# A change to a kernel

A Trainium2 kernel in Tile. Each change is traced through the code before it is run; then its result is given, and at the end why.

## The inputs

From the reference program:

~~~python
D_MODEL = 1024
BATCH = 1
SEQ = 512
DEPTH = 2
N_MIXERS = 2
N_GLA = (DEPTH + 1) // 2
N_MLA = DEPTH // 2
EPS = 1e-6
GLA_HEADS = 4
GLA_DK = D_MODEL // 2 // GLA_HEADS
GLA_DV = D_MODEL // GLA_HEADS
GLA_GATE_RANK = 16
GLA_TAU = 16.0
GLA_CHUNK = 64
MLA_HEADS = 8
MLA_NOPE = 128
MLA_ROPE = 64
MLA_VDIM = 128
MLA_Q_RANK = 384
MLA_KV_RANK = 256
ROPE_THETA = 10000.0
Q_BLOCK = 128
D_FF = -(-8 * D_MODEL // (3 * 256)) * 256
kernel_name = "hybrid_gla_mla_adaln_trunk"
_drawn_inputs = setup_inputs
def setup_inputs(seed: int = 0) -> dict:
    key = jax.random.key(seed)
    ks = jax.random.split(key, 24)
    D = D_MODEL
    f32 = jnp.float32
    def w(k, shape, fan_in):
        return jax.random.normal(k, shape, f32) * (fan_in ** -0.5)
    def gain(k, shape):
        return 1.0 + 0.02 * jax.random.normal(k, shape, f32)
    x = jax.random.normal(ks[0], (BATCH, SEQ, D), f32)
    c = jax.random.normal(ks[1], (BATCH, D), f32)
    offsets = jax.random.randint(ks[2], (BATCH, 1), 0, 4096, dtype=jnp.int32)
    positions = offsets + jnp.arange(SEQ, dtype=jnp.int32)[None, :]
    gla_in = 2 * GLA_HEADS * GLA_DK + 2 * GLA_HEADS * GLA_DV + GLA_GATE_RANK
    mla_in = MLA_Q_RANK + MLA_KV_RANK + MLA_ROPE
    return {
        "x": x,
        "c": c,
        "positions": positions,
        "ada_w": w(ks[3], (DEPTH, D, 6 * D), D),
        "ada_b": 0.02 * jax.random.normal(ks[4], (DEPTH, 6 * D), f32),
        "norm_mix": gain(ks[5], (DEPTH, D)),
        "norm_ffn": gain(ks[6], (DEPTH, D)),
        "gla_w_in": w(ks[7], (N_GLA, D, gla_in), D),
        "gla_w_gate": w(ks[8], (N_GLA, GLA_GATE_RANK, GLA_HEADS * GLA_DK), GLA_GATE_RANK),
        "gla_b_gate": 0.1 * jax.random.normal(ks[9], (N_GLA, GLA_HEADS * GLA_DK), f32),
        "gla_g_out": gain(ks[10], (N_GLA, GLA_DV)),
        "gla_w_out": w(ks[11], (N_GLA, GLA_HEADS * GLA_DV, D), GLA_HEADS * GLA_DV),
        "mla_w_in": w(ks[12], (N_MLA, D, mla_in), D),
        "mla_g_q": gain(ks[13], (N_MLA, MLA_Q_RANK)),
        "mla_w_q_up": w(ks[14], (N_MLA, MLA_Q_RANK, MLA_HEADS * (MLA_NOPE + MLA_ROPE)), MLA_Q_RANK),
        "mla_g_kv": gain(ks[15], (N_MLA, MLA_KV_RANK)),
        "mla_w_kv_up": w(ks[16], (N_MLA, MLA_KV_RANK, MLA_HEADS * (MLA_NOPE + MLA_VDIM)), MLA_KV_RANK),
        "mla_w_out": w(ks[17], (N_MLA, MLA_HEADS * MLA_VDIM, D), MLA_HEADS * MLA_VDIM),
        "ffn_w_in": w(ks[18], (DEPTH, D, 2 * D_FF), D),
        "ffn_w_out": w(ks[19], (DEPTH, D_FF, D), D_FF),
        "final_norm": gain(ks[20], (D,)),
    }
def setup_inputs(seed=0):
    import zlib
    import numpy as np
    out = dict(_drawn_inputs(seed))
    spreads = {}
    factors = {'norm_mix': 3.167,
     'norm_ffn': 3.002,
     'gla_g_out': 5.271,
     'mla_g_q': 8.0,
     'mla_g_kv': 8.0,
     'final_norm': 2.957}
    for name, (base, spread) in spreads.items():
        noise = np.random.default_rng([zlib.crc32(name.encode()), seed]).standard_normal(out[name].shape)
        drawn = base * np.exp(spread * noise) if base else spread * noise
        out[name] = __import__('jax').numpy.asarray(drawn.astype(out[name].dtype))
    for name, factor in factors.items():
        out[name] = (out[name] * factor).astype(out[name].dtype)
    return out
~~~

## The kernel

This version passes the check below.

~~~python
from contextlib import ExitStack
import numpy as np
import concourse.bass as bass
import concourse.tile as tile
from concourse import mybir
from concourse._compat import with_exitstack
F32 = mybir.dt.float32
F32R = mybir.dt.float32r
BF16 = mybir.dt.bfloat16
I32 = mybir.dt.int32
AF = mybir.ActivationFunctionType
ALU = mybir.AluOpType
AX = mybir.AxisListType
PSUM = bass.MemoryType.PSUM
P = 128
D = 1024
S = 512
KD = D // P
NT = S // P
EPS = 1e-6
H = 4
DK = 128
DV = 256
RANK = 16
TAU = 16.0
MH = 8
NOPE = 128
ROPE = 64
VD = 128
QR = 384
KVR = 256
DFF = 2816
NFF = DFF // P
FF_CHUNKS = ((0, 8), (8, 15), (15, 22))
LEVELS = (1, 2, 4, 8, 16, 32, 64)
C_ADAB = 0
C_NMIX = 96
C_NFFN = 112
C_FIN = 128
C_GOUT = 136
C_BG = 138
C_GQ = 142
C_GKV = 145
C_FREQ = 147
NC_COL = 148
K_ID = 0
K_CAUS = 128
NK_COL = 256
MAGIC = 12582912.0
TWO_PI = 6.283185307179586476925286766559
def _parts(bits, n):
    v, out = TWO_PI, []
    for i in range(n):
        if i == n - 1:
            out.append(float(np.float32(v)))
            break
        e = int(np.floor(np.log2(abs(v)))) + 1
        q = 2.0 ** (e - bits)
        p = np.floor(v / q) * q
        out.append(float(p))
        v -= p
    return out
@with_exitstack
def trunk(ctx: ExitStack, tc: tile.TileContext, t: dict, out: bass.AP):
    nc = tc.nc
    cst = ctx.enter_context(tc.tile_pool(name="cst", bufs=1))
    wp = ctx.enter_context(tc.tile_pool(name="wp", bufs=3))
    ap_ = ctx.enter_context(tc.tile_pool(name="ada", bufs=2))
    ring = ctx.enter_context(tc.tile_pool(name="ring", bufs=1))
    sm = ctx.enter_context(tc.tile_pool(name="sm", bufs=4))
    att = ctx.enter_context(tc.tile_pool(name="att", bufs=2))
    psm = ctx.enter_context(tc.tile_pool(name="psm", bufs=4, space=PSUM))
    psa = ctx.enter_context(tc.tile_pool(name="psa", bufs=4, space=PSUM))
    NRING = 54
    def R(name, dt=F32, cols=S):
        return ring.tile([P, cols], dt, tag="ring", name=name, bufs=NRING)
    def bank(name):
        return psm.tile([P, S], F32, tag="mm", name=name)
    def abank(name):
        return psa.tile([P, S], F32, tag="aux", name=name)
    cols = cst.tile([P, NC_COL], F32, name="cols")
    kc = cst.tile([P, NK_COL], F32, name="kc")
    lm = cst.tile([P, 7 * 64], I32, name="lm")
    cact = cst.tile([P, D], F32, name="cact")
    x = [cst.tile([P, S], F32, name=f"x{k}") for k in range(KD)]
    ident = kc[:, K_ID:K_ID + P]
    ones = cst.tile([P, 1], F32, name="ones")
    nc.vector.memset(ones, 1.0)
    identr = cst.tile([P, P], F32R, name="identr")
    causr = cst.tile([P, P], F32R, name="causr")
    nc.scalar.dma_start(out=cact, in_=t["c"].to_broadcast([P, D]))
    nc.scalar.dma_start(out=cols, in_=t["cols"])
    nc.scalar.dma_start(out=kc, in_=t["kc"])
    nc.scalar.dma_start(out=lm, in_=t["lm"])
    for k in range(KD):
        nc.sync.dma_start(out=x[k], in_=t["x"][k])
    nc.scalar.activation(out=cact, in_=cact, func=AF.Silu)
    nc.vector.tensor_copy(out=identr, in_=ident)
    nc.vector.tensor_copy(out=causr, in_=kc[:, K_CAUS:K_CAUS + P])
    mod = [[cst.tile([P, KD], F32, name=f"mod{l}_{g}") for g in range(6)] for l in range(2)]
    def ada(l, g, k):
        n = g * KD + k
        w = ap_.tile([P, D], F32, tag="adaw", name="adaw")
        nc.sync.dma_start(out=w, in_=t["ada"][l * 48 + n])
        junk = ap_.tile([P, D], BF16, tag="junk", name="junk", bufs=1)
        m = mod[l][g][:, k:k + 1]
        acc = sm.tile([P, 1], F32, tag="adac", name="adac")
        nc.vector.scalar_tensor_tensor(out=junk, in0=w, scalar=1.0, in1=cact,
                                       op0=ALU.mult, op1=ALU.mult, accum_out=acc)
        nc.vector.tensor_tensor(out=m, in0=acc, in1=cols[:, C_ADAB + l * 48 + n:C_ADAB + l * 48 + n + 1],
                                op=ALU.add)
    gs_t = [[cst.tile([P, KD], F32, name=f"gs{l}_{j}") for j in range(2)] for l in range(2)]
    def gain(l, j, k):
        base = (C_NMIX if j == 0 else C_NFFN) + l * KD + k
        nc.vector.scalar_tensor_tensor(out=gs_t[l][j][:, k:k + 1], in0=mod[l][1 + 3 * j][:, k:k + 1],
                                       scalar=1.0, in1=cols[:, base:base + 1],
                                       op0=ALU.add, op1=ALU.mult)
    last = {}
    def wunit(src, n=1024, home=None):
        raw = wp.tile([P, 1024], F32, tag="raw", name="raw")
        nc.sync.dma_start(out=raw[:, :n], in_=src)
        if home is None:
            wh = wp.tile([P, 1024], F32R, tag="wh", name="wh")
            wl = wp.tile([P, 1024], F32R, tag="wl", name="wl")
        else:
            wh, wl = home
        nc.scalar.copy(out=wh[:, :n], in_=raw[:, :n])
        ins = nc.vector.tensor_tensor(out=wl[:, :n], in0=raw[:, :n], in1=wh[:, :n].bitcast(F32), op=ALU.subtract)
        last["w"] = ins.ins
        return wh, wl
    def mm3(ps, a, b, start, stop):
        (ah, al), (bh, bl) = a, b
        nc.tensor.matmul(ps, lhsT=ah, rhs=bh, start=start, stop=False)
        nc.tensor.matmul(ps, lhsT=ah, rhs=bl, start=False, stop=False)
        nc.tensor.matmul(ps, lhsT=al, rhs=bh, start=False, stop=stop)
    def sl(pair, *idx):
        return pair[0][idx], pair[1][idx]
    FULL = slice(0, S)
    HALVES = (slice(0, S // 2), slice(S // 2, S))
    def proj(ps, w, rhs, wk0=0, c=FULL):
        n = len(rhs)
        for k in range(n):
            wc = slice((wk0 + k) * P, (wk0 + k + 1) * P)
            mm3(ps[:, c], sl(w, slice(None), wc), sl(rhs[k], slice(None), c), k == 0, k == n - 1)
    def split(src, name, hi_scale=None):
        hi = R(name + "h", F32R)
        lo = R(name + "l", F32R)
        nc.scalar.copy(out=hi, in_=src)
        nc.vector.tensor_tensor(out=lo, in0=src, in1=hi.bitcast(F32), op=ALU.subtract)
        return hi, lo
    def rsqrt_small(y, v, n):
        y0 = sm.tile([P, n], I32, tag="rs_y", name="rs_y")
        nc.vector.tensor_scalar(out=y0, in0=v.bitcast(I32), scalar1=-0.5, scalar2=float(0x5F3759DF),
                                op0=ALU.mult, op1=ALU.add)
        cur = y0.bitcast(F32)
        for it in range(3):
            a = sm.tile([P, n], F32, tag="rs_a", name="rs_a")
            b = sm.tile([P, n], F32, tag="rs_b", name="rs_b")
            nc.vector.tensor_tensor(out=a, in0=cur, in1=cur, op=ALU.mult)
            nc.vector.scalar_tensor_tensor(out=b, in0=a, scalar=-0.5, in1=v, op0=ALU.mult, op1=ALU.mult)
            o = y if it == 2 else sm.tile([P, n], F32, tag="rs_o", name="rs_o")
            ins = nc.vector.scalar_tensor_tensor(out=o, in0=b, scalar=1.5, in1=cur, op0=ALU.add, op1=ALU.mult)
            cur = o
        last["rs"] = ins.ins
    def rstd_stats(acc, width, name, c=FULL):
        n = (c.stop - c.start) // P
        with tc.high_priority():
            st = abank(name + "_st")
            for i in range(n):
                nc.tensor.matmul(st[:, i:i + 1], lhsT=acc[:, c.start + i * P:c.start + (i + 1) * P], rhs=ones,
                                 start=(i == 0), stop=(i == n - 1))
            v = sm.tile([P, n], F32, tag="rs_v", name="rs_v")
            nc.vector.tensor_scalar(out=v, in0=st[:, :n], scalar1=1.0 / width, scalar2=EPS,
                                    op0=ALU.mult, op1=ALU.add)
            y = sm.tile([P, n], F32, tag="rs_f", name="rs_f")
            rsqrt_small(y, v, n)
        return y
    def rstd_spread(y, r, name, c=FULL):
        n = (c.stop - c.start) // P
        with tc.high_priority():
            bc = abank(name + "_bc")
            for i in range(n):
                nc.tensor.matmul(bc[:, i * P:(i + 1) * P], lhsT=y[:, i:i + 1].to_broadcast([P, P]), rhs=ident,
                                 start=(i == 0), stop=(i == n - 1))
            nc.scalar.copy(out=r[:, c], in_=bc[:, :n * P])
    def rstd_bcast(acc, width, name):
        r = R(name + "_r")
        rstd_spread(rstd_stats(acc, width, name), r, name)
        return r
    class SumSq:
        def __init__(self):
            self.acc = R("acc")
            self.begun = set()
        def add(self, src, c=FULL):
            if all(i in self.begun for i in range(c.start, c.stop, P)):
                sq = R("sq")
                nc.scalar.activation(out=sq[:, c], in_=src, func=AF.Square)
                nc.vector.tensor_tensor(out=self.acc[:, c], in0=self.acc[:, c], in1=sq[:, c], op=ALU.add)
            else:
                nc.scalar.activation(out=self.acc[:, c], in_=src, func=AF.Square)
                self.begun |= set(range(c.start, c.stop, P))
    def modulated(hk, k, l, j, rstd, c=FULL):
        hi, lo = hk
        u = R("u")
        nc.vector.scalar_tensor_tensor(out=u[:, c], in0=x[k][:, c], scalar=gs_t[l][j][:, k:k + 1], in1=rstd[:, c],
                                       op0=ALU.mult, op1=ALU.mult)
        sh = mod[l][3 * j][:, k:k + 1]
        nc.scalar.activation(out=hi[:, c], in_=u[:, c], func=AF.Identity, bias=sh)
        nc.vector.scalar_tensor_tensor(out=lo[:, c], in0=u[:, c], scalar=sh, in1=hi[:, c].bitcast(F32),
                                       op0=ALU.add, op1=ALU.subtract)
    def h_tiles():
        return [(R("hh", F32R), R("hl", F32R)) for _ in range(KD)]
    def residual(ps, k, l, j, ss, c=FULL):
        ins = nc.vector.scalar_tensor_tensor(out=x[k][:, c], in0=ps[:, c], scalar=mod[l][2 + 3 * j][:, k:k + 1],
                                             in1=x[k][:, c], op0=ALU.mult, op1=ALU.add)
        if ss is not None:
            ss.add(x[k][:, c], c)
        return ins
    def att_tiles():
        return (att.tile([P, 1664], F32R, tag="ah", name="ah"), att.tile([P, 1664], F32R, tag="al", name="al"))
    def att_split(dst, view, src, pview=lambda a: a):
        hi, lo = view(dst[0]), view(dst[1])
        nc.scalar.copy(out=hi, in_=pview(src))
        nc.vector.tensor_tensor(out=lo, in0=pview(src), in1=hi.bitcast(F32), op=ALU.subtract)
    NH = 3
    def out_proj(src, rhs, l, j, nk=KD):
        for n in range(KD):
            w = wunit(src[n], nk * P)
            ps = bank("op")
            proj(ps, w, rhs)
            residual(ps, n, l, j, None)
    def boundary(src, rhs, l, j, nk, name, also=None, grp=None, gl_=None, gj=None, take=None):
        ss = SumSq()
        A, B = HALVES
        nf = KD - NH
        for n in range(nf):
            w = wunit(src[n], nk * P)
            ps = bank("op")
            proj(ps, w, rhs)
            ins = residual(ps, n, l, j, ss)
            if also is not None:
                with tc.issue_after(ins.ins):
                    also(n)
                    if n >= 2:
                        also(n + 3)
        gw = []
        if grp is not None:
            gw = [wunit(grp[u], home=att_tiles()) for u in range(2)]
        ws = [wunit(src[n], nk * P) for n in range(nf, KD)]
        rstd = R("rstd")
        h = h_tiles() if grp is not None else None
        def half(n, c, cut_=None):
            ps = bank("op") if c is A else abank("op")
            for k in range(nk):
                wc = slice(k * P, (k + 1) * P)
                mm3(ps[:, c], sl(ws[n - nf], slice(None), wc), sl(rhs[k], slice(None), c), k == 0, k == nk - 1)
                if cut_ is not None and k == 2:
                    cut_()
            residual(ps, n, l, j, ss, c)
        def group(c, ps, ks):
            for k in ks:
                modulated(h[k], k, gl_, gj, rstd, c)
                for i in range(4):
                    wc = slice((k % 2) * S + i * P, (k % 2) * S + (i + 1) * P)
                    mm3(ps[i][:, c], sl(gw[k // 2], slice(None), wc), sl(h[k], slice(None), c),
                        k == 0, k == KD - 1)
        with tc.manual_schedule(engines={mybir.EngineType.PE}):
            for n in range(nf, KD):
                half(n, A)
            half(nf, B)
            ya = rstd_stats(ss.acc, D, name, A)
            half(nf + 1, B)
            half(nf + 2, B, lambda: rstd_spread(ya, rstd, name, A))
            if grp is None:
                yb = rstd_stats(ss.acc, D, name, B)
                rstd_spread(yb, rstd, name, B)
                return rstd
            with tc.issue_after(last["rs"]):
                gw += [wunit(grp[u]) for u in range(2, 4)]
                pa = [bank("fg") for _ in range(4)]
                group(A, pa, range(0, 2))
                yb = rstd_stats(ss.acc, D, name, B)
                group(A, pa, range(2, 6))
                rstd_spread(yb, rstd, name, B)
                group(A, pa, range(6, 8))
                pb = [abank("fg") for _ in range(4)]
                group(B, pb, range(0, 8))
            take(A, pa)
            take(B, pb)
        return h
    ss = SumSq()
    for k in range(KD):
        ss.add(x[k])
    rstd = rstd_bcast(ss.acc, D, "n0")
    h = h_tiles()
    pko = [bank(f"ko{i}") for i in range(4)] + [abank(f"ko{i}") for i in range(4, 6)]
    for k in range(KD):
        ada(0, 1, k)
        ada(0, 0, k)
        gain(0, 0, k)
        w = wunit(t["gla_ko"][k], 6 * P)
        modulated(h[k], k, 0, 0, rstd)
        for i in range(6):
            mm3(pko[i], sl(w, slice(None), slice(i * P, (i + 1) * P)), h[k], k == 0, k == KD - 1)
    wg = R("wg")
    nc.sync.dma_start(out=wg[:RANK], in_=t["wg"])
    wgh, wgl = R("wgh", F32R), R("wgl", F32R)
    nc.scalar.copy(out=wgh[:RANK], in_=wg[:RANK])
    nc.vector.tensor_tensor(out=wgl[:RANK], in0=wg[:RANK], in1=wgh[:RANK].bitcast(F32), op=ALU.subtract)
    gh, gl = R("glrh", F32R), R("glrl", F32R)
    nc.scalar.copy(out=gh[:RANK], in_=pko[0][:RANK])
    nc.vector.tensor_tensor(out=gl[:RANK], in0=pko[0][:RANK], in1=gh[:RANK].bitcast(F32), op=ALU.subtract)
    qk = {}
    def take(nm, hd, ps):
        r = R(nm)
        if nm == "q":
            nc.scalar.mul(r, ps, DK ** -0.5)
        else:
            nc.scalar.copy(out=r, in_=ps)
        qk[(nm, hd)] = r
    heads = {}
    def log_gate(hd):
        ps = abank("gate")
        c = slice(hd * DK, (hd + 1) * DK)
        mm3(ps, (wgh[:RANK, c], wgl[:RANK, c]), (gh[:RANK], gl[:RANK]), True, True)
        b = cols[:, C_BG + hd:C_BG + hd + 1]
        a = R("lga")
        nc.scalar.activation(out=a, in_=ps, func=AF.Abs, bias=b)
        nc.scalar.activation(out=a, in_=a, func=AF.Exp, scale=-1.0)
        nc.scalar.activation(out=a, in_=a, func=AF.Ln, bias=1.0)
        la = R("la")
        nc.vector.tensor_scalar(out=la, in0=ps, scalar1=b, scalar2=0.0, op0=ALU.add, op1=ALU.min)
        nc.vector.tensor_tensor(out=la, in0=la, in1=a, op=ALU.subtract)
        e1 = R("e1")
        nc.scalar.activation(out=e1, in_=la, func=AF.Exp, scale=1.0 / TAU)
        tt = R("tt")
        off, prev, n = 0, la, S
        offs = {}
        while n > 2:
            n //= 2
            pv = prev.rearrange("p (a b) -> p a b", b=2)
            nc.vector.tensor_tensor(out=tt[:, off:off + n], in0=pv[:, :, 0], in1=pv[:, :, 1], op=ALU.add)
            offs[S // n] = off
            prev = tt[:, off:off + n]
            off += n
        et = R("et")
        nc.scalar.activation(out=et[:, :off], in_=tt[:, :off], func=AF.Exp, scale=1.0 / TAU)
        heads[hd] = dict(e1=e1, et=et, offs=offs)
    def head_setup(hd):
        d = heads[hd]
        qs, kr = qk[("q", hd)], qk[("k", hd)]
        dg = R("dg")
        ps = abank("lv0")
        for i in range(NT):
            c = slice(i * P, (i + 1) * P)
            nc.tensor.matmul(ps[:, c], lhsT=kr[:, c], rhs=qs[:, c], start=(i == 0), stop=(i == NT - 1))
        nc.vector.tensor_tensor(out=dg.rearrange("p (a b) -> p a b", b=P),
                                in0=ps.rearrange("p (a b) -> p a b", b=P),
                                in1=ident[:, None, :].to_broadcast([P, NT, P]), op=ALU.mult)
        qf = R("qf")
        nc.vector.tensor_tensor(out=qf, in0=qs, in1=d["e1"], op=ALU.mult)
        d.update(kr=kr, qf=qf, dg=dg)
    def level(hd, li, s):
        d = heads[hd]
        kr, qf, dg = d["kr"], d["qf"], d["dg"]
        ps = abank("lv")
        for i in range(NT):
            c = slice(i * P, (i + 1) * P)
            nc.tensor.matmul(ps[:, i * 64:(i + 1) * 64], lhsT=kr[:, c],
                             rhs=qf[:, c].rearrange("p (a b s) -> p a b s", b=2, s=s)[:, :, 1, :],
                             start=(i == 0), stop=(i == NT - 1))
        na = 64 // s
        o = dg.rearrange("p (t a b s) -> p t a b s", t=NT, b=2, s=s)[:, :, :, 1, :]
        mk = lm[:, li * 64:(li + 1) * 64]
        dd = ps[:, :256]
        if 1 < s < 64:
            mk = mk.rearrange("p (a s) -> p a s", s=s)[:, None, :, :].to_broadcast([P, NT, na, s])
            dd = dd.rearrange("p (t a s) -> p t a s", t=NT, s=s)
        else:
            o = o.rearrange("p t a s -> p t (a s)")
            mk = mk[:, None, :].to_broadcast([P, NT, 64])
            dd = dd.rearrange("p (t a) -> p t a", t=NT)
        nc.vector.copy_predicated(out=o, mask=mk, data=dd)
    def decay(hd, s):
        d = heads[hd]
        e = d["e1"] if s == 1 else d["et"][:, d["offs"][s]:d["offs"][s] + S // s]
        na = S // (2 * s)
        ev = e.rearrange("p (a b) -> p a b", b=2)
        qv = d["qf"].rearrange("p (a b s) -> p a b s", b=2, s=s)[:, :, 1, :]
        kv = d["kr"].rearrange("p (a b s) -> p a b s", b=2, s=s)[:, :, 0, :]
        nc.vector.tensor_tensor(out=qv, in0=qv, in1=ev[:, :, 0:1].to_broadcast([P, na, s]), op=ALU.mult)
        nc.vector.tensor_tensor(out=kv, in0=kv, in1=ev[:, :, 1:2].to_broadcast([P, na, s]), op=ALU.mult)
    def scores(hd):
        d = heads[hd]
        kr, qf = d["kr"], d["qf"]
        pa = abank("od_a")
        pb = abank("od_b")
        c = [slice(i * P, (i + 1) * P) for i in range(NT)]
        nc.tensor.matmul(pa[:, 0:P], lhsT=kr[:, c[0]], rhs=qf[:, c[1]], start=True, stop=False)
        nc.tensor.matmul(pa[:, P:2 * P], lhsT=kr[:, c[2]], rhs=qf[:, c[3]], start=False, stop=True)
        decay(hd, 128)
        nc.tensor.matmul(pb[:, 0:256], lhsT=kr[:, c[0]], rhs=qf[:, 256:512], start=True, stop=False)
        nc.tensor.matmul(pb[:, 256:512], lhsT=kr[:, c[1]], rhs=qf[:, 256:512], start=False, stop=True)
        a = att_tiles()
        at4 = lambda x, o, n, step, cnt: bass.AP(x.tensor, x.offset + o, [list(x.ap[0]), [step, cnt], [1, n]])
        two = lambda w: (lambda x: x.rearrange("p (a b) -> p a b", b=w))
        att_split(a, lambda x: at4(x, 0, P, S, 4), d["dg"], two(P))
        att_split(a, lambda x: at4(x, P, P, 2 * S, 2), pa[:, :256], two(P))
        att_split(a, lambda x: at4(x, 256, 256, 384, 2), pb, two(256))
        d["a"] = a
    def att_pv(po, v, vc, a):
        for j in range(NT):
            n = S - j * P
            mm3(po[:, j * P:], sl(v[j], slice(None), vc), sl(a, slice(None), slice(j * S, j * S + n)),
                j == 0, j == NT - 1)
    vt = {}
    def v_units(g):
        pv = [bank(f"v{i}") for i in range(NT)]
        for u in range(4):
            w = wunit(t["gla_v"][g * 4 + u])
            for kk in range(2):
                k = 2 * u + kk
                for i in range(NT):
                    mm3(pv[i], sl(h[k], slice(None), slice(i * P, (i + 1) * P)),
                        sl(w, slice(None), slice(kk * S, (kk + 1) * S)), k == 0, k == KD - 1)
            if u == 3:
                for i in range(NT):
                    vt[(g, i)] = split(pv[i], "v")
            yield
    def pv_head(hd):
        d = heads[hd]
        g, hh = divmod(hd, 2)
        ssq = SumSq()
        o = []
        for dv in range(2):
            ps = abank("pv")
            att_pv(ps, [vt[(g, j)] for j in range(NT)], slice(hh * DV + dv * P, hh * DV + (dv + 1) * P), d["a"])
            ot = R("o")
            nc.scalar.copy(out=ot, in_=ps)
            ssq.add(ot)
            o.append(ot)
        return o, rstd_bcast(ssq.acc, DV, "no")
    oh = {}
    sr = {}
    def r_tile(n):
        w = wunit(t["gla_r"][n])
        ps = bank("r")
        proj(ps, w, h)
        sr[n] = R("sr")
        nc.scalar.activation(out=sr[n], in_=ps, func=AF.Silu)
    def o_out(hd, o, rs):
        for dv in range(2):
            u = R("ou")
            nc.vector.scalar_tensor_tensor(out=u, in0=o[dv], scalar=cols[:, C_GOUT + dv:C_GOUT + dv + 1],
                                           in1=rs, op0=ALU.mult, op1=ALU.mult)
            last["o"] = nc.vector.tensor_tensor(out=u, in0=u, in1=sr[hd * 2 + dv], op=ALU.mult)
            oh[hd * 2 + dv] = split(u, "oh")
    def qk_rest(i):
        nm, hd = (("k", 2), ("q", 3), ("k", 3))[i]
        w = wunit(t["gla_qk"][i])
        ps = bank("qk")
        proj(ps, w, h)
        take(nm, hd, ps)
    take("q", 0, pko[1])
    take("k", 0, pko[2])
    log_gate(0)
    take("q", 1, pko[3])
    take("k", 1, pko[4])
    log_gate(1)
    take("q", 2, pko[5])
    head_setup(0)
    head_setup(1)
    qk_rest(0)
    log_gate(2)
    log_gate(3)
    head_setup(2)
    qk_rest(1)
    qk_rest(2)
    head_setup(3)
    fill = v_units(0)
    for li, s in enumerate(LEVELS):
        for hd in range(H):
            level(hd, li, s)
            decay(hd, s)
        next(fill, None)
    for _ in fill:
        pass
    scores(0)
    scores(1)
    fill = v_units(1)
    next(fill)
    r0 = pv_head(0)
    next(fill)
    r1 = pv_head(1)
    next(fill)
    next(fill)
    scores(2)
    r_tile(0)
    r_tile(1)
    o_out(0, *r0)
    scores(3)
    r_tile(2)
    r_tile(3)
    o_out(1, *r1)
    r2 = pv_head(2)
    r_tile(4)
    r_tile(5)
    o_out(2, *r2)
    r3 = pv_head(3)
    with tc.issue_after(last["o"].ins):
        for k in range(KD):
            ada(0, 2, k)
    r_tile(6)
    r_tile(7)
    o_out(3, *r3)
    oh = [oh[i] for i in range(KD)]
    pend_ada = [(0, 5, k) for k in range(KD)] + [(1, g, k) for g in (1, 0, 2, 4, 3, 5) for k in range(KD)]
    def more_ada(n):
        for _ in range(min(n, len(pend_ada))):
            l, g, k = pend_ada.pop(0)
            ada(l, g, k)
            if g in (1, 4):
                gain(l, g // 3, k)
    def also(n):
        ada(0, 4, n)
        ada(0, 3, n)
        gain(0, 1, n)
    rot = {}
    def rotary():
        pos = R("pos", I32)
        nc.sync.dma_start(out=pos, in_=t["pos"].to_broadcast([P, S]))
        ang = R("ang")
        nc.vector.tensor_copy(out=ang, in_=pos)
        nc.vector.tensor_scalar(out=ang, in0=ang, scalar1=cols[:, C_FREQ:C_FREQ + 1], scalar2=None, op0=ALU.mult)
        kk_ = R("kk")
        def reduce_by(magic, parts):
            nc.vector.tensor_scalar(out=kk_, in0=ang, scalar1=1.0 / TWO_PI, scalar2=magic, op0=ALU.mult, op1=ALU.add)
            nc.vector.tensor_scalar(out=kk_, in0=kk_, scalar1=-magic, scalar2=None, op0=ALU.add)
            for p in parts:
                nc.vector.scalar_tensor_tensor(out=ang, in0=kk_, scalar=-p, in1=ang, op0=ALU.mult, op1=ALU.add)
        reduce_by(MAGIC * 4096.0, _parts(7, 7))
        reduce_by(MAGIC, _parts(11, 4))
        PI = TWO_PI / 2
        nc.vector.tensor_scalar(out=ang, in0=ang, scalar1=3.1415925, scalar2=-3.1415925, op0=ALU.min, op1=ALU.max)
        sin, cos = R("sin"), R("cos")
        nc.scalar.activation(out=sin, in_=ang, func=AF.Sin)
        nc.scalar.activation(out=ang, in_=ang, func=AF.Abs)
        nc.vector.tensor_scalar(out=ang, in0=ang, scalar1=-1.0, scalar2=PI / 2, op0=ALU.mult, op1=ALU.add)
        nc.scalar.activation(out=cos, in_=ang, func=AF.Sin)
        rot["sin"], rot["cos"] = sin, cos
    def ffn(l, prev):
        act = {}
        def glu(i, pg, pu, c=FULL):
            if i not in act:
                act[i] = R("acth", F32R), R("actl", F32R)
            hi, lo = act[i]
            sg = R("sg")
            nc.scalar.activation(out=sg[:, c], in_=pg[:, c], func=AF.Silu)
            ins = nc.vector.tensor_tensor(out=sg[:, c], in0=sg[:, c], in1=pu[:, c], op=ALU.mult)
            nc.scalar.copy(out=hi[:, c], in_=sg[:, c])
            nc.vector.tensor_tensor(out=lo[:, c], in0=sg[:, c], in1=hi[:, c].bitcast(F32), op=ALU.subtract)
            return ins
        def take(c, ps):
            glu(0, ps[0], ps[1], c)
            glu(1, ps[2], ps[3], c)
        h = prev(grp=t["ffn_s"][l * 4:(l + 1) * 4], gl_=l, gj=1, take=take)
        for ci, (a, b) in enumerate(FF_CHUNKS):
            for i in range(max(a, 2), b):
                pr = []
                for gu in range(2):
                    w = wunit(t["ffn_in"][l * 40 + (i - 2) * 2 + gu])
                    ps = bank("f")
                    proj(ps, w, h)
                    pr.append(ps)
                ins = glu(i, *pr)
                if l == 0:
                    with tc.issue_after(ins.ins):
                        more_ada(3)
                        if i == 16:
                            rotary()
            src, rhs = t[f"ffn_o{ci}"][l * KD:(l + 1) * KD], [act[i] for i in range(a, b)]
            if ci < 2:
                out_proj(src, rhs, l, 1, nk=b - a)
        return lambda **kw: boundary(src, rhs, l, 1, b - a, f"nf{l}", **kw)
    nxt = ffn(0, lambda **kw: boundary(t["gla_wo"], oh, 0, 0, KD, "nm0", also=also, **kw))
    kvraw = [R("kvraw") for _ in range(2)]
    kraw = R("kraw")
    cqraw = [R("cqraw") for _ in range(3)]
    def take_c(c, ps):
        for r, p_ in zip(kvraw + [kraw, cqraw[0]], ps):
            nc.scalar.copy(out=r[:, c], in_=p_[:, c])
    h = nxt(grp=t["mla_in"], gl_=1, gj=0, take=take_c)
    def latent(raw, gcol, width, name):
        s2 = SumSq()
        for r in raw:
            s2.add(r)
        rs = rstd_bcast(s2.acc, width, name)
        o = []
        for i, r in enumerate(raw):
            nc.vector.scalar_tensor_tensor(out=r, in0=r, scalar=gcol[:, i:i + 1], in1=rs,
                                           op0=ALU.mult, op1=ALU.mult)
            o.append(split(r, name))
        return o
    ckv = latent(kvraw, cols[:, C_GKV:C_GKV + 2], KVR, "ckv")
    for i in range(2):
        w = wunit(t["mla_in2"][i])
        ps = bank("cq")
        proj(ps, w, h)
        nc.scalar.copy(out=cqraw[1 + i], in_=ps)
    sin, cos = rot["sin"], rot["cos"]
    krb = R("krb")
    HP = P // 2
    nc.vector.tensor_tensor(out=krb[:HP], in0=kraw[HP:], in1=sin[HP:], op=ALU.mult)
    nc.vector.tensor_tensor(out=krb[HP:], in0=kraw[:HP], in1=sin[:HP], op=ALU.mult)
    nc.vector.tensor_tensor(out=kraw, in0=kraw, in1=cos, op=ALU.mult)
    nc.vector.tensor_tensor(out=kraw[:HP], in0=kraw[:HP], in1=krb[:HP], op=ALU.subtract)
    nc.vector.tensor_tensor(out=kraw[HP:], in0=kraw[HP:], in1=krb[HP:], op=ALU.add)
    krh, krl = split(kraw, "krp")
    mv = {}
    def v_half(half):
        w = wunit(t["mla_v"][half])
        for i in range(NT):
            ps = abank("mv")
            for k in range(2):
                mm3(ps, sl(ckv[k], slice(None), slice(i * P, (i + 1) * P)),
                    sl(w, slice(None), slice(k * S, (k + 1) * S)), k == 0, k == 1)
            mv[(half, i)] = split(ps, "mv")
    oh2 = []
    qn, kn = {}, {}
    def kn_proj(half):
        w = wunit(t["mla_kn"][half])
        for hd in range(4 * half, 4 * half + 4):
            pk = bank("pk")
            proj(pk, w, ckv, wk0=2 * (hd % 4))
            kn[hd] = split(pk, "kn")
    v_half(0)
    kn_proj(0)
    gq = cst.tile([P, 3], F32, name="gq")
    nc.vector.tensor_scalar(out=gq, in0=cols[:, C_GQ:C_GQ + 3], scalar1=(NOPE + ROPE) ** -0.5, scalar2=None,
                            op0=ALU.mult)
    cq = latent(cqraw, gq, QR, "cq")
    qstack = {}
    def rope_group(g):
        pr = []
        for i in range(2):
            w = wunit(t["mla_qr"][g * 2 + i], 3 * P)
            ps = bank("qr")
            proj(ps, w, cq)
            pr.append(ps)
        r1, r2, tmp = R("r1"), R("r2"), R("tmp")
        nc.vector.tensor_tensor(out=r1, in0=pr[0], in1=cos, op=ALU.mult)
        nc.vector.tensor_tensor(out=tmp, in0=pr[1], in1=sin, op=ALU.mult)
        nc.vector.tensor_tensor(out=r1, in0=r1, in1=tmp, op=ALU.subtract)
        tmp = R("tmp")
        nc.vector.tensor_tensor(out=r2, in0=pr[0], in1=sin, op=ALU.mult)
        nc.vector.tensor_tensor(out=tmp, in0=pr[1], in1=cos, op=ALU.mult)
        nc.vector.tensor_tensor(out=r2, in0=r2, in1=tmp, op=ALU.add)
        s1 = split(r1, "r1s")
        s2 = split(r2, "r2s")
        for j in range(4):
            st = R("qst", F32R)
            rows = slice(j * 32, (j + 1) * 32)
            for n, src in enumerate((s1[0], s1[1], s2[0], s2[1])):
                nc.gpsimd.dma_start(out=st[n * 32:(n + 1) * 32], in_=src[rows])
            qstack[g * 4 + j] = st
    def qn_proj(hd):
        w = wunit(t["mla_qn"][hd], 3 * P)
        pq = bank("pq")
        proj(pq, w, cq)
        qn[hd] = split(pq, "qn")
    def mla_head(hd):
        q, k_ = qn.pop(hd), kn.pop(hd)
        st = qstack.pop(hd)
        ptile = []
        for qt in range(NT):
            n = (qt + 1) * P
            qc = slice(qt * P, (qt + 1) * P)
            ps = bank("sc")
            mm3(ps[:, :n], sl(q, slice(None), qc), (k_[0][:, :n], k_[1][:, :n]), True, False)
            nc.tensor.matmul(ps[:, :n], lhsT=st[:, qc], rhs=krh[:, :n], start=False, stop=False)
            nc.tensor.matmul(ps[:, :n], lhsT=st[:, qc], rhs=krl[:, :n], start=False, stop=False)
            nc.tensor.matmul(ps[:, n - P:n], lhsT=identr, rhs=causr, start=False, stop=True)
            mx = sm.tile([P, 1], F32, tag="mx", name="mx")
            nc.vector.tensor_reduce(out=mx, in_=ps[:, :n], axis=AX.X, op=ALU.max, negate=True)
            p = R("p")
            sum_ = sm.tile([P, 1], F32, tag="sum", name="sum")
            nc.scalar.activation(out=p[:, :n], in_=ps[:, :n], func=AF.Exp, bias=mx, accum_out=sum_)
            inv = sm.tile([P, 1], F32, tag="inv", name="inv")
            nc.vector.reciprocal(out=inv, in_=sum_)
            nc.vector.tensor_scalar(out=p[:, :n], in0=p[:, :n], scalar1=inv, scalar2=None, op0=ALU.mult)
            ptile.append(p)
        a = att_tiles()
        for j in range(NT):
            tp = abank("tp")
            for qt in range(j, NT):
                nc.tensor.transpose(out=tp[:, (qt - j) * P:(qt - j + 1) * P], in_=ptile[qt][:, j * P:(j + 1) * P],
                                    identity=ident)
            n = S - j * P
            att_split(a, lambda x: x[:, j * S:j * S + n], tp[:, :n])
        po = abank("po")
        half, hh = divmod(hd, 4)
        att_pv(po, [mv[(half, j)] for j in range(NT)], slice(hh * VD, (hh + 1) * VD), a)
        oh2.append(split(po, "oh2"))
    rope_group(0)
    qn_proj(0)
    qn_proj(1)
    for hd in range(MH):
        if hd + 2 < MH:
            qn_proj(hd + 2)
        if hd == 2:
            rope_group(1)
        if hd == 3:
            v_half(1)
            kn_proj(1)
        mla_head(hd)
    nxt = ffn(1, lambda **kw: boundary(t["mla_wo"], oh2, 1, 0, KD, "nm1", **kw))
    rstd = nxt()
    for c in HALVES:
        for k in range(KD):
            y = R("y")
            nc.vector.scalar_tensor_tensor(out=y[:, c], in0=x[k][:, c], scalar=cols[:, C_FIN + k:C_FIN + k + 1],
                                           in1=rstd[:, c], op0=ALU.mult, op1=ALU.mult)
            nc.sync.dma_start(out=out[k][:, c], in_=y[:, c])
def _pack(inp):
    f = lambda n: np.ascontiguousarray(np.asarray(inp[n]))
    d = {}
    def kouter(cols_list):
        w = np.concatenate(cols_list, axis=1)
        return np.ascontiguousarray(w.reshape(w.shape[0] // P, P, w.shape[1]))
    def outer(w):
        K, N = w.shape
        return np.ascontiguousarray(
            w.reshape(K // P, P, N // P, P).transpose(2, 1, 0, 3).reshape(N // P, P, K))
    def pairs(w):
        K, N = w.shape
        return np.ascontiguousarray(
            w.reshape(K // 256, 2, P, N).transpose(0, 2, 1, 3).reshape(K // 256, P, 2 * N))
    d["x"] = np.ascontiguousarray(f("x")[0].T.reshape(KD, P, S))
    d["c"] = f("c").reshape(1, D)
    d["pos"] = f("positions").reshape(1, S)
    aw = f("ada_w")
    d["ada"] = np.ascontiguousarray(aw.transpose(0, 2, 1).reshape(96, P, D))
    colv = np.zeros((P, NC_COL), np.float32)
    def put(base, v):
        v = np.asarray(v).reshape(-1, P).T
        colv[:, base:base + v.shape[1]] = v
    put(C_ADAB, f("ada_b"))
    put(C_NMIX, f("norm_mix"))
    put(C_NFFN, f("norm_ffn"))
    put(C_FIN, f("final_norm"))
    put(C_GOUT, f("gla_g_out"))
    put(C_BG, f("gla_b_gate"))
    put(C_GQ, f("mla_g_q"))
    put(C_GKV, f("mla_g_kv"))
    inv_freq = (10000.0 ** (-np.arange(0, ROPE, 2) / ROPE)).astype(np.float32)
    put(C_FREQ, np.tile(inv_freq, 4))
    d["cols"] = colv
    kcv = np.zeros((P, NK_COL), np.float32)
    kcv[:, K_ID:K_ID + P] = np.eye(P, dtype=np.float32)
    kcv[:, K_CAUS:K_CAUS + P] = np.where(np.arange(P)[None, :] > np.arange(P)[:, None], np.float32(-1e30), 0)
    d["kc"] = kcv
    j = np.arange(P)[:, None]
    lms = []
    for s in LEVELS:
        a = np.arange(64)[None, :] // s
        lms.append(((j // (2 * s) == a) & ((j // s) % 2 == 0)).astype(np.int32))
    d["lm"] = np.ascontiguousarray(np.concatenate(lms, axis=1))
    gw = f("gla_w_in")[0]
    q, k, v, r, glr = np.split(gw, [H * DK, 2 * H * DK, 2 * H * DK + H * DV, 2 * H * DK + 2 * H * DV], axis=1)
    glr = np.concatenate([glr, np.zeros((D, P - RANK), np.float32)], axis=1)
    hc = lambda w, i: w[:, i * DK:(i + 1) * DK]
    d["gla_ko"] = kouter([glr, hc(q, 0), hc(k, 0), hc(q, 1), hc(k, 1), hc(q, 2)])
    d["gla_qk"] = outer(np.concatenate([hc(k, 2), hc(q, 3), hc(k, 3)], axis=1))
    d["gla_v"] = np.concatenate([pairs(v[:, :512]), pairs(v[:, 512:])])
    d["gla_r"] = outer(r)
    d["wg"] = f("gla_w_gate")[0]
    d["gla_wo"] = outer(f("gla_w_out")[0])
    fi = f("ffn_w_in")
    fo = f("ffn_w_out")
    s_, u_, o_ = [], [], [[], [], []]
    for l in range(2):
        g_, up = fi[l][:, :DFF], fi[l][:, DFF:]
        s_.append(pairs(np.concatenate([g_[:, :P], up[:, :P], g_[:, P:2 * P], up[:, P:2 * P]], axis=1)))
        both = np.stack([outer(g_), outer(up)], axis=1)[2:]
        u_.append(both.reshape(40, P, D))
        for ci, (a, b) in enumerate(FF_CHUNKS):
            o_[ci].append(outer(fo[l][a * P:b * P]))
    d["ffn_s"] = np.concatenate(s_)
    d["ffn_in"] = np.concatenate(u_)
    for ci in range(3):
        d[f"ffn_o{ci}"] = np.concatenate(o_[ci])
    mw = f("mla_w_in")[0]
    cq, ckv, kr = np.split(mw, [QR, QR + KVR], axis=1)
    k1, k2 = kr[:, 0::2], kr[:, 1::2]
    d["mla_in"] = pairs(np.concatenate([ckv, k1, k1, k2, k2, cq[:, :P]], axis=1))
    d["mla_in2"] = outer(np.ascontiguousarray(cq[:, P:]))
    qu = f("mla_w_q_up")[0].reshape(QR, MH, NOPE + ROPE)
    kvu = f("mla_w_kv_up")[0].reshape(KVR, MH, NOPE + VD)
    d["mla_qn"] = outer(np.ascontiguousarray(qu[:, :, :NOPE]).reshape(QR, MH * NOPE))
    knw = outer(np.ascontiguousarray(kvu[:, :, :NOPE]).reshape(KVR, MH * NOPE))
    d["mla_kn"] = knw.reshape(2, 4, P, KVR).transpose(0, 2, 1, 3).reshape(2, P, 4 * KVR)
    rope = qu[:, :, NOPE:]
    tl = []
    for g in range(2):
        for e in range(2):
            tl.append(rope[:, g * 4:(g + 1) * 4, e::2].reshape(QR, P))
    d["mla_qr"] = outer(np.concatenate(tl, axis=1))
    vv = np.ascontiguousarray(kvu[:, :, NOPE:]).reshape(KVR, MH * VD)
    d["mla_v"] = np.concatenate([pairs(vv[:, :512]), pairs(vv[:, 512:])])
    d["mla_wo"] = outer(f("mla_w_out")[0])
    return {n: np.ascontiguousarray(a) for n, a in d.items()}
def kernel(**inputs):
    import concourse.bacc as bacc
    from concourse.bass_utils import run_bass_kernel_spmd
    arrays = _pack(inputs)
    nc = bacc.Bacc("TRN2", target_bir_lowering=False, num_devices=1)
    aps = {n: nc.dram_tensor(f"in_{n}", a.shape, mybir.dt.from_np(a.dtype), kind="ExternalInput").ap()
           for n, a in arrays.items()}
    out = nc.dram_tensor("out", (KD, P, S), F32, kind="ExternalOutput").ap()
    with tile.TileContext(nc) as tc:
        trunk(tc, aps, out)
    r = run_bass_kernel_spmd(nc, [{f"in_{n}": a for n, a in arrays.items()}], core_ids=[0])
    return np.ascontiguousarray(r.results[0]["out"].reshape(D, S).T).reshape(1, S, D)
~~~

## The check

Each version is built for the chip and then run in the instruction-level simulator with its race detector on. The run must end, and the outputs must be finite and agree with the reference within bounds. A version can fail by a data race, a semaphore race, a deadlock, NaN or inf, wrong values, a read of memory that it has not written, or a refusal by the build. The simulator fills memory that was never written with NaN and refuses most reads of bytes that still belong to an earlier tile. Tile gives a tile its slot at its first write; tiles of one tag take their slots in the order in which the code first writes them, while other ready work may be reordered; a deadlock over slots is found when the kernel is built.

## Change 1, to the kernel above

~~~diff
--- before.py
+++ after.py
@@ -293,14 +293,15 @@
         ss.add(x[k])
     rstd = rstd_bcast(ss.acc, D, "n0")
     h = h_tiles()
-    pko = [bank(f"ko{i}") for i in range(4)] + [abank(f"ko{i}") for i in range(4, 6)]
+    pko = [bank(f"ko{i}") for i in range(4)] + [abank(f"ko{i}") for i in range(4, 8)]
     for k in range(KD):
-        ada(0, 1, k)
-        ada(0, 0, k)
-        gain(0, 0, k)
-        w = wunit(t["gla_ko"][k], 6 * P)
+        with tc.issue_after(last["rs"]):
+            ada(0, 1, k)
+            ada(0, 0, k)
+            gain(0, 0, k)
+            w = wunit(t["gla_ko"][k])
         modulated(h[k], k, 0, 0, rstd)
-        for i in range(6):
+        for i in range(8):
             mm3(pko[i], sl(w, slice(None), slice(i * P, (i + 1) * P)), h[k], k == 0, k == KD - 1)
     wg = R("wg")
     nc.sync.dma_start(out=wg[:RANK], in_=t["wg"])
@@ -455,28 +456,19 @@
                                            in1=rs, op0=ALU.mult, op1=ALU.mult)
             last["o"] = nc.vector.tensor_tensor(out=u, in0=u, in1=sr[hd * 2 + dv], op=ALU.mult)
             oh[hd * 2 + dv] = split(u, "oh")
-    def qk_rest(i):
-        nm, hd = (("k", 2), ("q", 3), ("k", 3))[i]
-        w = wunit(t["gla_qk"][i])
-        ps = bank("qk")
-        proj(ps, w, h)
-        take(nm, hd, ps)
-    take("q", 0, pko[1])
-    take("k", 0, pko[2])
-    log_gate(0)
-    take("q", 1, pko[3])
-    take("k", 1, pko[4])
-    log_gate(1)
-    take("q", 2, pko[5])
-    head_setup(0)
-    head_setup(1)
-    qk_rest(0)
-    log_gate(2)
+    w = wunit(t["gla_qk"][0])
+    for i, hd in enumerate((0, 1, 2)):
+        take("q", hd, pko[1 + 2 * i])
+        take("k", hd, pko[2 + 2 * i])
+        log_gate(hd)
+        if hd == 0:
+            take("q", 3, pko[7])
+            ps = bank("qk")
+            proj(ps, w, h)
+            take("k", 3, ps)
     log_gate(3)
-    head_setup(2)
-    qk_rest(1)
-    qk_rest(2)
-    head_setup(3)
+    for hd in range(H):
+        head_setup(hd)
     fill = v_units(0)
     for li, s in enumerate(LEVELS):
         for hd in range(H):
@@ -630,7 +622,7 @@
     def kn_proj(half):
         w = wunit(t["mla_kn"][half])
         for hd in range(4 * half, 4 * half + 4):
-            pk = bank("pk")
+            pk = abank("pk")
             proj(pk, w, ckv, wk0=2 * (hd % 4))
             kn[hd] = split(pk, "kn")
     v_half(0)
@@ -644,7 +636,7 @@
         pr = []
         for i in range(2):
             w = wunit(t["mla_qr"][g * 2 + i], 3 * P)
-            ps = bank("qr")
+            ps = abank("qr")
             proj(ps, w, cq)
             pr.append(ps)
         r1, r2, tmp = R("r1"), R("r2"), R("tmp")
@@ -665,13 +657,13 @@
             qstack[g * 4 + j] = st
     def qn_proj(hd):
         w = wunit(t["mla_qn"][hd], 3 * P)
-        pq = bank("pq")
+        pq = abank("pq")
         proj(pq, w, cq)
         qn[hd] = split(pq, "qn")
-    def mla_head(hd):
+    def scores2(hd):
         q, k_ = qn.pop(hd), kn.pop(hd)
         st = qstack.pop(hd)
-        ptile = []
+        pt = []
         for qt in range(NT):
             n = (qt + 1) * P
             qc = slice(qt * P, (qt + 1) * P)
@@ -688,31 +680,43 @@
             inv = sm.tile([P, 1], F32, tag="inv", name="inv")
             nc.vector.reciprocal(out=inv, in_=sum_)
             nc.vector.tensor_scalar(out=p[:, :n], in0=p[:, :n], scalar1=inv, scalar2=None, op0=ALU.mult)
-            ptile.append(p)
+            pt.append(p)
+        prob[hd] = pt
+    def transpose2(hd):
+        pt = prob.pop(hd)
         a = att_tiles()
         for j in range(NT):
             tp = abank("tp")
             for qt in range(j, NT):
-                nc.tensor.transpose(out=tp[:, (qt - j) * P:(qt - j + 1) * P], in_=ptile[qt][:, j * P:(j + 1) * P],
+                nc.tensor.transpose(out=tp[:, (qt - j) * P:(qt - j + 1) * P], in_=pt[qt][:, j * P:(j + 1) * P],
                                     identity=ident)
             n = S - j * P
             att_split(a, lambda x: x[:, j * S:j * S + n], tp[:, :n])
+        atts[hd] = a
+    def pv2(hd):
         po = abank("po")
         half, hh = divmod(hd, 4)
-        att_pv(po, [mv[(half, j)] for j in range(NT)], slice(hh * VD, (hh + 1) * VD), a)
+        att_pv(po, [mv[(half, j)] for j in range(NT)], slice(hh * VD, (hh + 1) * VD), atts.pop(hd))
         oh2.append(split(po, "oh2"))
-    rope_group(0)
-    qn_proj(0)
-    qn_proj(1)
-    for hd in range(MH):
-        if hd + 2 < MH:
-            qn_proj(hd + 2)
-        if hd == 2:
-            rope_group(1)
-        if hd == 3:
-            v_half(1)
-            kn_proj(1)
-        mla_head(hd)
+    prob, atts = {}, {}
+    with tc.manual_schedule(engines={mybir.EngineType.PE}):
+        rope_group(0)
+        qn_proj(0)
+        qn_proj(1)
+        scores2(0)
+        for hd in range(MH):
+            if hd == 2:
+                v_half(1)
+            if hd == 3:
+                kn_proj(1)
+            if hd + 1 < MH:
+                scores2(hd + 1)
+            transpose2(hd)
+            if hd + 2 < MH:
+                qn_proj(hd + 2)
+            if hd == 1:
+                rope_group(1)
+            pv2(hd)
     nxt = ffn(1, lambda **kw: boundary(t["mla_wo"], oh2, 1, 0, KD, "nm1", **kw))
     rstd = nxt()
     for c in HALVES:
@@ -769,8 +773,8 @@
     q, k, v, r, glr = np.split(gw, [H * DK, 2 * H * DK, 2 * H * DK + H * DV, 2 * H * DK + 2 * H * DV], axis=1)
     glr = np.concatenate([glr, np.zeros((D, P - RANK), np.float32)], axis=1)
     hc = lambda w, i: w[:, i * DK:(i + 1) * DK]
-    d["gla_ko"] = kouter([glr, hc(q, 0), hc(k, 0), hc(q, 1), hc(k, 1), hc(q, 2)])
-    d["gla_qk"] = outer(np.concatenate([hc(k, 2), hc(q, 3), hc(k, 3)], axis=1))
+    d["gla_ko"] = kouter([glr, hc(q, 0), hc(k, 0), hc(q, 1), hc(k, 1), hc(q, 2), hc(k, 2), hc(q, 3)])
+    d["gla_qk"] = outer(np.ascontiguousarray(hc(k, 3)))
     d["gla_v"] = np.concatenate([pairs(v[:, :512]), pairs(v[:, 512:])])
     d["gla_r"] = outer(r)
     d["wg"] = f("gla_w_gate")[0]
~~~

### Trace

1. Hunks in order.
 - Projection loop: `pko` grows from 4+2 to 4+4 PSUM tiles (tags `mm` and `aux`). `ada`, `gain` and `wunit` move under `tc.issue_after(last["rs"])`. The weight unit goes from 768 to 1024 columns, with eight `mm3` per k.
 - GLA start: `qk_rest` goes. One loop does `take` and `log_gate` for heads 0 to 2, with q3 and the k3 projection inside the hd 0 trip. All four `head_setup` calls follow.
 - MLA: `pk`, `qr` and `pq` move from tag `mm` to tag `aux`. `mla_head` splits into `scores2`, `transpose2` and `pv2`, run under a manual PE order.
 - `_pack`: `gla_ko` gets k2 and q3; `gla_qk` keeps only k3.

2. Shapes and packing. `gla_ko` is [8, 128, 1024] and `wunit(t["gla_ko"][k])` loads n=1024 into a [P, 1024] tile, which fits. The column order is glr, q0, k0, q1, k1, q2, k2, q3. `pko[1 + 2 * i]` for i = 0, 1, 2 gives 1, 3, 5 = q0, q1, q2. `pko[2 + 2 * i]` gives 2, 4, 6 = k0, k1, k2, and `pko[7]` is q3. `gla_qk` is [1, 128, 1024], index 0, read by `proj` over k = 0..7. The names and data agree.

3. `issue_after(last["rs"])`. `last["rs"] = ins.ins` is set in `rsqrt_small`, called by `rstd_bcast(ss.acc, D, "n0")` before the loop. The edge runs from later Vector work to an earlier Vector instruction, and the statistics chain needs nothing from `ada` or `wunit`. No cycle arises here.

4. PSUM during the loop. Each tile is [P, 512] fp32 = 2 KiB = one bank. `psm` has 4 slots and `psa` has 4, which is all 8 banks. The "n0" `_st` and `_bc` tiles use `aux` earlier. They are released by the `tensor_scalar` that reads `st` and by the `nc.scalar.copy` into `r`, neither of which waits on `pko`. So `pko[4..7]` can be placed, and after k=0 the holders are: `mm` = pko 0..3, `aux` = pko 4..7. Accumulation groups sit one per bank, each with its own start, so no bits are cleared across groups.

5. After the loop, `gh` and `gl` read `pko[0]`, releasing an `mm` slot. Trip hd=0: `take("q", 0, pko[1])` and `take("k", 0, pko[2])` write two ring tiles and release two more `mm` slots. Still held: `mm` pko[3], and `aux` pko[4], [5], [6], [7], so every `aux` slot is in use.

6. Next is `log_gate(0)`: `ps = abank("gate")`, first written by `mm3(ps, (wgh...), (gh...), True, True)`. It is the fifth tile wanting `aux` while four are live. Which instructions free one?
 - pko[4] (k1): `take("k", 1, pko[4])` in trip hd=1.
 - pko[5] (q2) and pko[6] (k2): the takes of trip hd=2.
 - pko[7] (q3): `take("q", 3, pko[7])`, which stands after `log_gate(hd)` in trip hd=0.
 All four readers come later in the code than the gate matmul.

7. Could those readers be reordered ahead of the gate, as copies on ScalarE that are otherwise ready? Each writes a new tile: `r = R(nm)`, and `R` is `ring.tile([P, cols], dt, tag="ring", ...)`. Inside `log_gate(0)`, `a = R("lga")` is first written by `nc.scalar.activation(out=a, in_=ps, func=AF.Abs, bias=b)`, then `la`, `e1`, `tt` and `et` follow, all in tag `ring`. Tiles of one tag are first written in code order, so the q3 copy must follow the first write of `lga` and the four tiles after it. Free ring slots do not help; the order binds, not the count.

8. Closing the loop. The gate matmul waits for an `aux` slot. The slot waits for a take of pko 4, 5, 6 or 7. Each of those takes waits for its ring turn behind `lga`. `lga` reads `ps`, so it waits for the gate matmul. No edge can be met first. Does the old code escape it? There `pko` used only two `aux` slots, so the first gate found two free. With 4 of 4 held the slack is zero.

9. Does the k3 `bank("qk")` matter? At that point pko 0, 1 and 2 would have left `mm`, so a slot exists; it would not block by itself. The three later `log_gate` calls never come into question.

10. MLA order in brief. `scores2(hd+1)` at hd=3 reads `kn[4]`, made by `kn_proj(1)` just before it. `qstack[4]` comes from `rope_group(1)` at hd=1, and `qn[4]` from `qn_proj(4)` at hd=2. `pv2(4)` reads `mv[(1, j)]` from `v_half(1)` at hd=2. Producers precede readers on PE.

11. `aux` in MLA's manual PE order: `rope_group` holds two; `pk`, `pq`, `mv`, `tp` and `po` hold one each until a `split` or `att_split`. Four slots suffice in program order. `att` has 2 buffers per tag, and `pv2(hd)` comes before `transpose2(hd+1)`, so at most one pair need be live.

12. Ring load at `kn_proj(1)`, hd=3: krh/krl 2, ckv 4, cq 6, mv 16, kn4..7 8, qn4 2, qst4..7 4, p of head 3 4, oh2 of heads 0..2 6. The sum is 52 of 54. After that ckv is dead (48), and `scores2(4)` adds 4, giving 52. Tight, though it fits.

13. Weighing. Values, shapes and MLA readiness show no fault. The cycle in steps 6 to 8 rests on slot counts and tag order alone, is independent of timing, and is met near the start. The forecast is that the build's scheduler finds the gate tile of `log_gate(0)` waiting for an `aux` slot that can never be released, and reports a deadlock.

Verdict before the run: it deadlocks (chance of passing: 4 in 100).

### Result

The version deadlocked.

~~~text
DeadlockException: Deadlock detected!
Tile adaw_1868 (needed by I-1869, InstDMACopy from kernel.py::104) is waiting for a slot of tag 'adaw' (without tag= or offset=, a tile's tag is its name) of pool 'ada' (bufs=2); all of that tag's slots are held by adaw_1856, adaw_1862.
Tile gate_603 (needed by I-604, InstMatmult from kernel.py::133) is waiting for a slot of tag 'aux' of pool 'psa' (bufs=4); all of that tag's slots are held by ko4_203, ko5_204, ko6_205, ko7_206.
Tile wh_996 (needed by I-998, InstTensorCopy from kernel.py::127) is waiting for a slot of tag 'wh' (without tag= or offset=, a tile's tag is its name) of pool 'wp' (bufs=3); all of that tag's slots are held by wh_810, wh_872, wh_934.
Tile v2_806 (needed by I-820, InstMatmult from kernel.py::133) is waiting for a slot of tag 'mm' of pool 'psm' (bufs=4); all of that tag's slots are held by ko3_202, qk_629, v0_804, v1_805.
Tile raw_1370 (needed by I-1371, InstDMACopy from kernel.py::121) is waiting for a slot of tag 'raw' (without tag= or offset=, a tile's tag is its name) of pool 'wp' (bufs=3); all of that tag's slots are held by raw_1172, raw_1271, raw_994.
If the tiles on a line above must be live at the same time, raise bufs= for their tag or give some of them another tag.
  line 824, in kernel: with tile.TileContext(nc) as tc:
~~~

## Trying a fix

Steps 6 to 8 found this: gate_603 is the fifth `aux` tile, held out by ko4_203, ko5_204, ko6_205 and ko7_206. One reader must precede the first gate. `take("q", 3, pko[7])` already stands in that trip, so moving it ahead of `log_gate(hd)` keeps everything else.

~~~diff
--- before.py
+++ after.py
@@ -461,7 +461,8 @@
         take("q", hd, pko[1 + 2 * i])
         take("k", hd, pko[2 + 2 * i])
+        if hd == 0:
+            take("q", 3, pko[7])
         log_gate(hd)
         if hd == 0:
-            take("q", 3, pko[7])
             ps = bank("qk")
             proj(ps, w, h)
~~~

The q3 copy now takes its ring turn before `lga` and frees the slot of `pko[7]` for gate 0. The take of k1 frees another before gate 1, and those of q2 and k2 precede gate 2. No tile is added. The remaining risk is the MLA part, not reached before: `kn_proj(1)` brings the ring to 52 of 54, and its four `aux` slots suffice in code order. A pass is likely. Chance of passing: 88 in 100.

The patched version passed the check.

The pass confirms that the deadlock is gone and that the MLA part, unchanged by the patch, builds and runs to correct values in the simulator; the patched version was not run on a chip. The patch cures the fault and adds no wait beyond the q3 copy's earlier turn in the ring. It gives up no part of the change. By the same order of first writes, moving `log_gate(hd)` below the whole `if hd == 0:` block should mend it too; that form was not run.

## Why change 1 failed

The deciding rule, that tiles of one tag are first written in code order, is stated in the check. It holds for `ring` as well as for `aux`, so a ready ScalarE copy cannot pass the gate's own ring tiles. The message names the four holders of `aux` but not this order in `ring`; the patch moves one reader ahead of the gate, changes no `bufs`, and passes, which bears the order out. It also clears the other four lines of the message without touching their tags.

On a chip. The build stops while the instructions are being ordered, so no program exists and nothing reaches a chip.

The trace in hindsight. The forecast was right, and steps 6 to 8 decided it. The doubts of steps 10 to 12 about the MLA part could not be settled by the failed build; the patched version keeps that code unchanged and passes, which agrees with the count of 52 of 54 ring tiles but does not measure it.

To carry over. When a change makes long-lived tiles fill every slot of a tag, take each later tile of that tag and check that all the readers of some holder can run before its first write, counting the code order of first writes in every tag that those readers write.
